# A change to a kernel

A Trainium2 kernel in Tile. Each change is traced through the code before it is run; then its result is given, and at the end why.

## The inputs

From the reference program:

~~~python
D_MODEL = 1024
BATCH = 1
SEQ = 2048
DEPTH = 1
HEAD_DIM = 64
A_HEADS = 6
A_WIDTH = A_HEADS * HEAD_DIM
DILATED_PATTERNS = ((128, 1), (512, 4), (2048, 16))
B_HEADS = 6
B_NOPE = 64
B_ROPE = 32
B_VDIM = 64
Q_RANK = 192
KV_RANK = 128
B_WIDTH = B_HEADS * B_VDIM
ROPE_THETA = 10000.0
QBLOCK = 128
C_GROUPS = 4
C_GROUP_DIM = 64
C_WIDTH = C_GROUPS * C_GROUP_DIM
CHUNK = 128
MIX_WIDTH = A_WIDTH + B_WIDTH + C_WIDTH
D_FF = 4 * D_MODEL
ALPHA = (2 * DEPTH) ** 0.25
BETA = (8 * DEPTH) ** -0.25
EPS = 1e-5
NEG_INF = -1e30
OFF_CQ = 3 * A_WIDTH
OFF_CKV = OFF_CQ + Q_RANK
OFF_KPE = OFF_CKV + KV_RANK
OFF_U = OFF_KPE + B_ROPE
OFF_V = OFF_U + C_WIDTH
P_IN = OFF_V + C_WIDTH
kernel_name = 'hybrid_dilated_mla_sgu_deepnorm_encoder'
_first_inputs = setup_inputs
_narrow_inputs = setup_inputs
~~~

The reference program's inputs, by name, type and shape:

~~~text
x: float32 [1, 2048, 1024]
w_in: float32 [1, 1024, 2016]
q_norm: float32 [1, 192]
w_q_up: float32 [1, 192, 576]
kv_norm: float32 [1, 128]
w_kv_up: float32 [1, 128, 768]
sgu_ln_g: float32 [1, 256]
sgu_ln_b: float32 [1, 256]
sgu_w: float32 [1, 4, 128, 128]
sgu_b: float32 [1, 4, 128]
mix_norm: float32 [1, 1024]
w_out: float32 [1, 1024, 1024]
ln1_g: float32 [1, 1024]
ln1_b: float32 [1, 1024]
w_ff1: float32 [1, 1024, 4096]
b_ff1: float32 [1, 4096]
w_ff2: float32 [1, 4096, 1024]
b_ff2: float32 [1, 1024]
ln2_g: float32 [1, 1024]
ln2_b: float32 [1, 1024]
~~~

## The kernel

This version passes the check below. Parts that the changes do not touch are left out, as marked.

~~~python
import math
from contextlib import ExitStack
import numpy as np
import concourse.bass as bass
import concourse.tile as tile
from concourse import mybir
from concourse._compat import with_exitstack
from concourse.masks import make_identity
F32 = mybir.dt.float32
F32R = mybir.dt.float32r
AF = mybir.ActivationFunctionType
ALU = mybir.AluOpType
AX = mybir.AxisListType
PSUM = bass.MemoryType.PSUM
DRAM = bass.MemoryType.DRAM
S = 2048
DM = 1024
DFF = 4096
P = 128
NH = 6
HD = 64
EPS = 1e-5
ALPHA = 2.0 ** 0.25
TB = 512
NB = S // TB
NT = S // P
KD = DM // P
SLOPES = [float(np.float32(2.0 ** (-8.0 * (i + 1) / NH))) for i in range(NH)]
DILS = (1, 4, 16)
BIG = 1e30
def f(ap):
    return ap.bitcast(F32)
@with_exitstack
def hybrid_layer(ctx: ExitStack, tc: tile.TileContext, a):
    nc = tc.nc
    act, dve, pool, pe, sp = nc.scalar, nc.vector, nc.gpsimd, nc.tensor, nc.sync
    cpool = ctx.enter_context(tc.tile_pool(name="const", bufs=1))
    dpool = ctx.enter_context(tc.tile_pool(name="scratch", bufs=1, space=DRAM))
    ident = cpool.tile([P, P], F32, name="ident")
    make_identity(nc, ident)
    ones = cpool.tile([P, 2], F32, name="ones")
# ... lines 42 to 62 stand in the diff
        pe.matmul(ps, wh, xl, start=False, stop=last)
    def rstd(sp_pool, out, var, n, scale, tag):
        t = sp_pool.tile([P, 16], F32, tag=tag, name=tag)
        dve.tensor_scalar(t[:, :n], var, scale, EPS, ALU.mult, ALU.add)
        pool.tensor_tensor(out, t[:, :n], mhalf[:, :n], op=ALU.pow)
    def bcast(ap, n=P):
        return ap.to_broadcast([n, ap.shape[-1]])
    def projection():
        with ExitStack() as es:
            wp = es.enter_context(tc.tile_pool(name="p1w", bufs=2))
            xp = es.enter_context(tc.tile_pool(name="p1x", bufs=2))
            up = es.enter_context(tc.tile_pool(name="p1u", bufs=1))
            op = es.enter_context(tc.tile_pool(name="p1o", bufs=2))
            pp = es.enter_context(tc.tile_pool(name="p1p", bufs=6, space=PSUM))
            p2 = es.enter_context(tc.tile_pool(name="p1q", bufs=1, space=PSUM))
            wsh = up.tile([P, 4, P], F32R, name="wsh")
            wsl = up.tile([P, 4, P], F32R, name="wsl")
            lng = up.tile([P, 256], F32, name="lng")
            lnb = up.tile([P, 256], F32, name="lnb")
            bs = up.tile([P, 4], F32, name="bs")
            gains = up.tile([P, 3], F32, name="gains")
# ... lines 84 to 88 left out
                wsr = wp.tile([P, 4, P], F32, tag="wmr", name="wsr")
# ... lines 90 to 92 left out
            def load_x(b):
                xh = xp.tile([P, KD, TB], F32R, tag="xh", name=f"xh{b}")
                xl = xp.tile([P, KD, TB], F32R, tag="xl", name=f"xl{b}")
                for q in range(4):
                    xr = xp.tile([P, 2, TB], F32, tag="xr", name=f"xr{b}_{q}")
                    dma(xr, a["xT"][:, 2 * q:2 * q + 2, b * TB:(b + 1) * TB])
                    act.copy(xh[:, 2 * q:2 * q + 2], xr)
                    dve.tensor_tensor(xl[:, 2 * q:2 * q + 2], xr, f(xh[:, 2 * q:2 * q + 2]), op=ALU.subtract)
                return xh, xl
            def load_wf(nm, src, w=1024, two=False):
                wr = wp.tile([P, 1024], F32, tag="wfr", name=f"wfr{nm}")
                if two:
                    dma(wr[0:64, :w], src)
                    dma(wr[64:128, :w], src)
                else:
                    dma(wr[:, :w], src)
                wh = wp.tile([P, 1024], F32R, tag="wfh", name=f"wfh{nm}", bufs=3)
                wl = wp.tile([P, 1024], F32R, tag="wfl", name=f"wfl{nm}", bufs=3)
                act.copy(wh[:, :w], wr[:, :w])
                pool.tensor_tensor(wl[:, :w], wr[:, :w], f(wh[:, :w]), op=ALU.subtract)
                return wh, wl
            def load_wm(nm, w):
                wh = wp.tile([P, KD, 512], F32R, tag="wmh", name=f"wmh_{nm}", bufs=1)
                wl = wp.tile([P, KD, 512], F32R, tag="wml", name=f"wml_{nm}", bufs=1)
                for k in range(KD):
                    wr = wp.tile([P, 512], F32, tag="wmr", name=f"wmr_{nm}{k}")
                    dma(wr[:, :w], a[nm][:, k])
# ... lines 120 to 132 stand in the diff
                def feature(i, b, xb, w):
                    tb = slice(b * TB, (b + 1) * TB)
                    ps = pp.tile([P, TB], F32, tag="mm", name=f"psf{i}_{b}")
                    for k in range(KD):
# ... lines 137 to 150 stand in the diff
                        ws.append(load_wf("0", a["wf"][0]))
                    xs.append(load_x(b))
                    if b == 2 * hf:
                        for i in (1, 2):
                            ws.append(load_wf(f"{i}", a["wf"][i]))
                    sq = [feature(i, b, xs[-1], ws[i]) for i in range(3)]
                    for t in range(4):
                        col = (b % 2) * 4 + t
                        tk = slice(t * P, (t + 1) * P)
                        pe.matmul(ssq[:, 0, col:col + 1], sq[0][:, tk], ones[:, 0:1], start=True, stop=False)
                        pe.matmul(ssq[:, 0, col:col + 1], sq[1][0:64, tk], ones[0:64, 0:1], start=False, stop=True)
                        pe.matmul(ssq[:, 1, col:col + 1], sq[2][:, tk], ones[:, 0:1], start=True, stop=True)
                rr = op.tile([P, 2, 8], F32, tag="rr", name=f"rr{hf}")
                for g, n in ((0, 192), (1, 128)):
                    rstd(op, rr[:, g], ssq[:, g], 8, 1.0 / n, f"rst{g}")
                    dma(r_d[hf][g:g + 1, :].rearrange("o (n p) -> (o p) n", p=P), rr[:, g])
# ... lines 167 to 169 left out
                U = up.tile([P, 8, 256], F32, tag="U", name=f"U{hf}")
                V = up.tile([P, 8, 256], F32, tag="V", name=f"V{hf}")
                mv = op.tile([P, 8, 2], F32, tag="mv", name=f"mv{hf}")
                for i in range(8):
                    xb, tk = xs[i // 4], slice((i % 4) * P, (i % 4 + 1) * P)
                    ps = pp.tile([P, TB], F32, tag="mm", name=f"psuv{hf}_{i}")
# ... lines 176 to 182 left out
                def gate_norm():
# ... lines 184 to 187 left out
                    for j in range(8):
                        dve.tensor_scalar(V[:, j], V[:, j], mv[:, j, 0:1], rv[:, j:j + 1], ALU.subtract, ALU.mult)
                        dve.tensor_tensor(V[:, j], V[:, j], lng, op=ALU.mult)
                        pool.tensor_tensor(V[:, j], V[:, j], lnb, op=ALU.add)
                    for j in range(0, 8, 2):
                        act.copy(vh[:, j:j + 2], V[:, j:j + 2])
                        pool.tensor_tensor(vl[:, j:j + 2], V[:, j:j + 2], f(vh[:, j:j + 2]), op=ALU.subtract)
                    return vh, vl
                def gate_mix(vh, vl):
                    for g in range(4):
                        gs = slice(g * 64, (g + 1) * 64)
                        ps = pp.tile([P, TB], F32, tag="mm", name=f"psc{hf}_{g}")
                        pv = ps.rearrange("p (n c) -> p n c", c=64)
                        mm3(pv, wsh[:, g], wsl[:, g], vh[:, :, gs], vl[:, :, gs], True, True)
                        dve.scalar_tensor_tensor(U[:, :, gs], pv, bs[:, g:g + 1], U[:, :, gs], ALU.add, ALU.mult)
                    sc = op.tile([P, 8], F32, tag="sc", name=f"sc{hf}")
                    for j in range(8):
                        jk = op.tile([P, TB], F32, tag="rb", name=f"jk{hf}_{j}")
                        dve.tensor_tensor_reduce(jk[:, :256], U[:, j], U[:, j], 1.0, 0.0, ALU.mult, ALU.add, sc[:, j:j + 1])
                    rc = op.tile([P, 8], F32, tag="rc", name=f"rc{hf}")
                    rstd(op, rc, sc, 8, 1.0 / 256, "rst1")
                    for j in range(8):
                        dve.tensor_scalar(U[:, j], U[:, j], rc[:, j:j + 1], None, ALU.mult)
                def gate_out():
                    for ft in range(2):
                        for q in range(2):
# ... lines 214 to 306 stand in the diff
                        feature(i, 2 * hf + b, xs[b], w)
                    if i == 3:
                        cn = norm_latents()
# ... lines 310 to 316 stand in the diff
                        gate_out()
                wh, wl = load_wm("wva", 384)
                for i in range(8):
                    xb, tk = xs[i // 4], slice((i % 4) * P, (i % 4 + 1) * P)
# ... lines 321 to 331 stand in the diff
        kp = es.enter_context(tc.tile_pool(name="mk", bufs=1))
        qp = es.enter_context(tc.tile_pool(name="mq", bufs=3))
        ep = es.enter_context(tc.tile_pool(name="me", bufs=3))
        fp = es.enter_context(tc.tile_pool(name="mf", bufs=1))
        dp = es.enter_context(tc.tile_pool(name="md", bufs=3, space=DRAM))
        p_av = es.enter_context(tc.tile_pool(name="mav", bufs=1, space=PSUM))
# ... lines 338 to 362 stand in the diff
        def max_to(s, lim):
            kh = K[s["h"] % 2][0]
            while s["c"] < lim:
                c = s["c"]
                qt, kc = c // 4, c % 4
                ps = p_mx.tile([P, TB], F32, tag="mx", name=f"mx{s['h']}_{s['b']}_{c}")
                pe.matmul(ps, s["QH"][0:96, qt * P:(qt + 1) * P], kh[0:96, kc * TB:(kc + 1) * TB], start=True, stop=True)
                dve.tensor_reduce(s["m16"][:, qt, kc:kc + 1], ps, AX.X, ALU.max)
                s["c"] = c + 1
                if c == 15:
                    m4 = qp.tile([P, 4], F32R, tag="m4", name=f"m4{s['h']}_{s['b']}")
                    dve.tensor_reduce(m4, s["m16"], AX.X, ALU.max, negate=True)
                    mr = dp.tile([1, TB], F32, tag="mr", name=f"mr{s['h']}_{s['b']}")
                    dma(mr.rearrange("o (n p) -> (o p) n", p=P), f(m4))
                    dma(f(s["QH"][96:97, :]), mr)
        def score(s, kt):
            h, b = s["h"], s["b"]
            kk = slice(kt * P, (kt + 1) * P)
            kh, kl = K[h % 2]
            nm = f"{h}_{b}_{kt}"
            if kt == 0:
                s["ac"] = p_ac.tile([P, TB], F32, tag="ac", name=f"ac{nm}")
            st = p_st.tile([P, TB], F32, tag="st", name=f"st{nm}")
            pe.matmul(st, kl[0:96, kk], s["QH"][0:96], start=True, stop=False)
            pe.matmul(st, kh[0:96, kk], s["QL"][0:96], start=False, stop=False)
            pe.matmul(st, kh[0:97, kk], s["QH"][0:97], start=False, stop=True)
            pr = ep.tile([P, TB], F32, tag="pr", name=f"pr{nm}")
# ... lines 390 to 408 left out
        def finish(s):
# ... lines 410 to 412 left out
            act.copy(acs, s["ac"])
            a1 = fp.tile([64, TB], F32, tag="a1", name=f"a1{nm}")
            act.copy(a1, s["av"][64:128])
            y = fp.tile([64, TB], F32, tag="y", name=f"y{nm}", bufs=2)
            dve.tensor_tensor(y, s["av"][0:64], a1, op=ALU.add)
            rc = fp.tile([P, 4], F32, tag="rc", name=f"rc{nm}")
            rb = fp.tile([64, TB], F32, tag="rbc", name=f"rbc{nm}", bufs=2)
            def den():
# ... lines 421 to 426 left out
                dma(rb, bcast(rd, 64))
            def store():
                pool.tensor_tensor(y, y, rb, op=ALU.mult)
                r0 = (h % 2) * 64
                dma(y_d[3 + h // 2][r0:r0 + 64, b * TB:(b + 1) * TB], y)
            due.append([2, den])
            due.append([6, store])
        def tick():
            for e in due:
                e[0] -= 1
# ... lines 437 to 447 stand in the diff
            cur = ahead.pop(i)
            nxt = None
            for kt in range(NT):
                queue.append(score(cur, kt))
                if i == 0:
# ... lines 453 to 464 stand in the diff
                yield
        for e in queue:
            value(*e)
            tick()
        while due:
            tick()
    def dilated(es, p_st, p_mx):
        qp = es.enter_context(tc.tile_pool(name="aq", bufs=2))
        ep = es.enter_context(tc.tile_pool(name="ae", bufs=3))
        fp = es.enter_context(tc.tile_pool(name="af", bufs=1))
        dp = es.enter_context(tc.tile_pool(name="ad", bufs=2, space=DRAM))
        p_av = es.enter_context(tc.tile_pool(name="aav", bufs=1, space=PSUM))
        D = fp.tile([P, 256], F32, name="D")
        dma(D, a["dist"])
        def prep(h):
            hp, o = h // 2, (h % 2) * 64
            rows = slice(o, o + 64)
            s = dict(h=h)
            QA = qp.tile([P, S], F32R, tag="QA", name=f"QA{h}")
# ... lines 484 to 509 stand in the diff
        def tok(ap, d, r, i0, n):
            if d == 1:
                return ap[:, i0:i0 + n]
            return ap[:, r + i0 * d:r + (i0 + n - 1) * d + 1:d]
        def tiles(p):
            d = DILS[p]
            L = S // d
            out = []
            for r in range(d):
                for n in range(L // P):
                    w0, w1 = max(0, n * P - 64), min(L, n * P + 192)
                    out.append((r, n, w0, w1 - w0, w0 - (n * P - 64)))
            return out
        units = []
        for p in range(3):
            ts_ = tiles(p)
            g = 4 if p == 2 else 2
            for u in range(0, len(ts_), g):
                units.append((p, ts_[u:u + g], u))
        NU = len(units)
        def max_to(s, lim):
            while s["u"] < lim:
                u = s["u"]
                p, tl, base = units[u]
                d = DILS[p]
                ps = p_mx.tile([P, TB], F32, tag="mx", name=f"amx{s['h']}_{u}")
                pitch = TB // len(tl)
                for j, (r, n, w0, w, o) in enumerate(tl):
                    pe.matmul(ps[:, j * pitch:j * pitch + w], tok(s["QA"][0:64], d, r, n * P, P),
                              tok(s["KA"][0:64], d, r, w0, w), start=True, stop=True)
                for j, (r, n, w0, w, o) in enumerate(tl):
                    col = {0: n, 1: n * 4 + r, 2: r}[p]
                    jk = ep.tile([P, 256], F32, tag="jk", name=f"jk{s['h']}_{u}_{j}", bufs=1)
                    dve.tensor_tensor_reduce(jk[:, :w], ps[:, j * pitch:j * pitch + w], s["bias"][p][:, o:o + w],
                                             1.0, -3e38, ALU.add, ALU.max, s["mc"][:, p, col:col + 1])
                s["u"] = u + 1
                if s["u"] == NU:
                    max_done(s)
        def max_done(s):
# ... lines 549 to 555 left out
            mm = qp.tile([P, 16], F32R, tag="mm", name=f"mm{h}")
# ... lines 557 to 568 left out
        def av_parts(p, tl):
            out = []
            for j, (r, n, w0, w, o) in enumerate(tl):
                if p == 0:
                    a0 = w0
                    while a0 < w0 + w:
                        bk = (a0 + 64) // TB
                        a1 = min(w0 + w, (bk + 1) * TB - 64)
                        out.append((bk, a0 - (bk * TB - 64), j, a0 - w0, a1 - a0))
                        a0 = a1
                elif p == 1:
                    out.append((r, w0, j, 0, w))
                else:
                    out.append((r // 4, (r % 4) * P, j, 0, w))
            return out
        sched = []
        for u, (p, tl, base) in enumerate(units):
            for part in av_parts(p, tl):
                sched.append((u, p) + part)
        first, last = {}, {}
        for i, e in enumerate(sched):
            first.setdefault((e[1], e[2]), i)
            last[(e[1], e[2])] = i
        def score(s, u):
            p, tl, base = units[u]
            d = DILS[p]
            h = s["h"]
            pitch = TB // len(tl)
            nm = f"{h}_{u}"
            st = p_st.tile([P, TB], F32, tag="st", name=f"ast{nm}")
            for j, (r, n, w0, w, o) in enumerate(tl):
                cs_ = slice(j * pitch, j * pitch + w)
# ... lines 601 to 607 stand in the diff
                rng = [(0, TB)]
                dve.tensor_tensor(tt.rearrange("p (j w) -> p j w", w=P), st.rearrange("p (j w) -> p j w", w=P),
                                  b[:, None, 64:192].to_broadcast([P, 4, P]), op=ALU.add)
            elif ws == [256, 256]:
                rng = [(0, TB)]
                dve.tensor_tensor(tt.rearrange("p (j w) -> p j w", w=256), st.rearrange("p (j w) -> p j w", w=256),
                                  b[:, None, :].to_broadcast([P, 2, 256]), op=ALU.add)
            else:
                rng = []
                for j, (r, n, w0, w, o) in enumerate(tl):
                    rng.append((j * pitch, j * pitch + w))
                    dve.tensor_tensor(tt[:, j * pitch:j * pitch + w], st[:, j * pitch:j * pitch + w], b[:, o:o + w], op=ALU.add)
                if ws[0] == 256:
                    rng = [(0, pitch + ws[1])]
            for x0, x1 in rng:
                act.activation(pr[:, x0:x1], tt[:, x0:x1], AF.Exp, scale=0.125)
            return pr
        def value(s, u, pr):
            h = s["h"]
            for i, (uu, p, bk, c0, j, x0, w) in enumerate(sched):
                if uu != u:
                    continue
                key = (p, bk)
# ... lines 631 to 637 stand in the diff
                    if p == 0:
                        t0 = max(0, bk * TB - 64)
                        t1 = min(S, bk * TB + 448)
                        act.copy(acc[:, t0:t1], src[0:65, t0 - (bk * TB - 64):t1 - (bk * TB - 64)])
                    elif p == 1:
                        dst = tok(acc, 4, bk, 0, 512)
                        dve.tensor_tensor(dst, src[0:65], dst, op=ALU.add)
                    else:
                        dst = acc.rearrange("p (i r) -> p r i", r=16)[:, 4 * bk:4 * bk + 4, :]
                        dve.tensor_tensor(dst, src[0:65].rearrange("p (r i) -> p r i", r=4), dst, op=ALU.add)
        def finish(s):
            h, acc = s["h"], s["acc"]
            dd = dp.tile([1, S], F32, tag="dd", name=f"dd{h}")
            dma(dd, acc[64:65, :])
            dc = fp.tile([P, 16], F32, tag="dc", name=f"dc{h}")
            dma(dc, dd.rearrange("o (p r) -> (o p) r", p=P))
            rc = fp.tile([P, 16], F32, tag="rc", name=f"arc{h}")
            rd = dp.tile([1, S], F32, tag="rd", name=f"ard{h}")
# ... lines 656 to 658 left out
            def store(q):
                rb = fp.tile([64, TB], F32, tag="rb", name=f"arb{h}_{q}", bufs=2)
                qs = slice(q * TB, (q + 1) * TB)
                dma(rb, bcast(rd[:, qs], 64))
                pool.tensor_tensor(acc[0:64, qs], acc[0:64, qs], rb, op=ALU.mult)
                r0 = (h % 2) * 64
                dma(y_d[h // 2][r0:r0 + 64, qs], acc[0:64, qs])
            due.append([2, inv])
# ... lines 667 to 673 stand in the diff
        while due:
            tick()
        yield
        yield
        for h in range(NH):
            nxt = None
# ... lines 680 to 696 stand in the diff
            tick()
    def attention():
        with ExitStack() as es:
            p_st = es.enter_context(tc.tile_pool(name="ast", bufs=3, space=PSUM))
            p_mx = es.enter_context(tc.tile_pool(name="amx", bufs=2, space=PSUM))
# ... lines 702 to 721 left out
        act.activation(t, t, AF.Identity, bias=nb, scale=r)
        pool.tensor_tensor(t, t, g, op=ALU.mult)
        eng_b.tensor_tensor(t, t, b, op=ALU.add)
    def out_projection():
        with ExitStack() as es:
            wp = es.enter_context(tc.tile_pool(name="ow", bufs=1))
            yp = es.enter_context(tc.tile_pool(name="oy", bufs=2))
            tp = es.enter_context(tc.tile_pool(name="ot", bufs=2))
            pp = es.enter_context(tc.tile_pool(name="op", bufs=2, space=PSUM))
            p1 = es.enter_context(tc.tile_pool(name="op1", bufs=1, space=PSUM))
# ... lines 732 to 742 left out
            def load_y(b):
# ... lines 744 to 746 left out
                for g, ks in enumerate(((0, 1, 2), (3, 4, 5), (6, 7))):
                    sq = []
# ... lines 749 to 756 left out
                            q = yp.tile([P, TB], F32, tag="sq", name=f"osq{b}_{k}", bufs=3)
# ... lines 758 to 767 left out
            for b in range(NB):
# ... lines 769 to 772 left out
                for t in range(4):
                    row = b * TB + t * P
                    tk = slice(t * P, (t + 1) * P)
                    xt = tp.tile([P, DM], F32, tag="xt", name=f"xt{b}_{t}")
                    dma(xt, a["x"][row:row + P, :])
                    for n in range(2):
                        cs_ = slice(n * 512, (n + 1) * 512)
# ... lines 780 to 790 left out
    def feed_forward():
        NCH = DFF // 256
        with ExitStack() as es:
            cp = es.enter_context(tc.tile_pool(name="fc", bufs=1))
            wp = es.enter_context(tc.tile_pool(name="fw", bufs=2))
            hp = es.enter_context(tc.tile_pool(name="fh", bufs=4))
            tp = es.enter_context(tc.tile_pool(name="ft", bufs=2))
            p1 = es.enter_context(tc.tile_pool(name="fp1", bufs=4, space=PSUM))
# ... lines 799 to 806 left out
            for hf in range(2):
# ... lines 808 to 810 left out
                for b in range(2):
                    for k in range(KD):
                        pt = p1.tile([P, TB], F32, tag="p1", name=f"pt{hf}_{b}_{k}")
                        for j in range(4):
                            pe.transpose(pt[:, j * P:(j + 1) * P], acc[:, 4 * b + j, k * P:(k + 1) * P], ident)
                        cs_ = slice(b * TB, (b + 1) * TB)
# ... lines 817 to 824 left out
                for c in range(NCH):
                    hid, w2 = [], []
                    for j in range(2):
                        ft = 2 * c + j
# ... lines 829 to 843 left out
                        hl = hp.tile([P, 1024], F32R, tag="hl", name=f"hl{nm}")
                        for b in range(2):
                            cs_ = slice(b * TB, (b + 1) * TB)
# ... lines 847 to 849 left out
                            rl = tp.tile([P, TB], F32, tag="rl", name=f"rl{nm}_{b}")
# ... lines 851 to 869 left out
        for t, src in s(locals()):
# ... lines 871 to 880 left out
        for t, dst in s(locals()):
# ... lines 882 to 892 left out
    kt = lambda m: c(m.reshape(KD, P, -1).transpose(1, 0, 2))
# ... lines 894 to 897 left out
    wkv = n["w_kv_up"][0].reshape(128, NH, 2, HD)
# ... lines 899 to 904 left out
    co, si = np.cos(ang).astype(np.float32).T, np.sin(ang).astype(np.float32).T
# ... lines 906 to 910 left out
        wq0=c(wq[:128]), wq1=c(wq[128:]), wkv=c(np.concatenate([wkv[:, :, 0].reshape(128, 384), wkv[:, :, 1].reshape(128, 384)], axis=1)),
# ... lines 912 to 914 left out
        w1=c(n["w_ff1"][0].reshape(KD, P, DFF // P, P).transpose(2, 1, 0, 3)), b_ff1T=c(n["b_ff1"][0].reshape(DFF // P, P).T),
# ... lines 916 to 931 left out
~~~

## The check

Each version is built for the chip and then run in the instruction-level simulator with its race detector on. The run must end, and the outputs must be finite and agree with the reference within bounds. A version can fail by a data race, a semaphore race, a deadlock, NaN or inf, wrong values, a read of memory that it has not written, or a refusal by the build. The simulator fills memory that was never written with NaN and refuses most reads of bytes that still belong to an earlier tile. Tile gives a tile its slot at its first write; tiles of one tag take their slots in the order in which the code first writes them, while other ready work may be reordered; a deadlock over slots is found when the kernel is built.

## Change 1, to the kernel above

~~~diff
--- before.py
+++ after.py
@@ -42,21 +42,22 @@
     pool.memset(ones, 1.0)
     mhalf = cpool.tile([P, 16], F32, name="mhalf")
     pool.memset(mhalf, -0.5)
-    dt_ = lambda shape, nm, dt=F32R: dpool.tile(shape, dt, name=nm)
-    c_d = [dt_([P, S], f"c_d{i}", F32) for i in range(3)]
-    r_d = [dt_([2, S // 2], f"r_d{i}", F32) for i in range(2)]
-    qa_d = [[dt_([P, S], f"qa_d{i}{x}") for x in "hl"] for i in range(3)]
-    ka_d = [[dt_([P, S], f"ka_d{i}{x}") for x in "hl"] for i in range(3)]
-    va_d = dt_([S, NH, 66], "va_d", F32)
-    qn_d = [[dt_([P, S], f"qn_d{i}{x}") for x in "hl"] for i in range(3)]
-    qp_d = [[dt_([P, S], f"qp_d{i}{x}") for x in "hl"] for i in range(2)]
-    kn_d = [[dt_([P, S], f"kn_d{i}{x}") for x in "hl"] for i in range(3)]
-    kp_d = [dt_([32, S], f"kp_d{x}") for x in "hl"]
-    vv_d = dt_([NH, P, NT, P], "vv_d")
-    y_d = [dt_([P, S], f"y_d{i}", F32) for i in range(8)]
-    x1_d = [dt_([S // 2, DM], f"x1_d{i}", F32) for i in range(2)]
+    dt_ = lambda shape, nm: dpool.tile(shape, F32, name=nm)
+    r_d = [dt_([2, S // 2], f"r_d{i}") for i in range(2)]
+    qa_d = [dt_([P, S], f"qa_d{i}") for i in range(3)]
+    ka_d = [dt_([P, S], f"ka_d{i}") for i in range(3)]
+    va_d = dt_([S, NH, 66], "va_d")
+    qn_d = [dt_([P, S], f"qn_d{i}") for i in range(3)]
+    kn_d = [dt_([P, S], f"kn_d{i}") for i in range(3)]
+    qp_d = [dt_([P, S], f"qp_d{i}") for i in range(2)]
+    kp_d = dt_([32, S], "kp_d")
+    vb_d = dt_([3, P, NT, P], "vb_d")
+    y_d = [dt_([P, S], f"y_d{i}") for i in range(8)]
+    x1_d = [dt_([S // 2, DM], f"x1_d{i}") for i in range(2)]
     def dma(out, in_):
         sp.dma_start(f(out) if out.dtype == F32R else out, f(in_) if in_.dtype == F32R else in_)
+    def put(out, in_):
+        act.dma_start(f(out) if out.dtype == F32R else out, f(in_) if in_.dtype == F32R else in_)
     def mm3(ps, wh, wl, xh, xl, first, last):
         pe.matmul(ps, wh, xh, start=first, stop=False)
         pe.matmul(ps, wl, xh, start=False, stop=False)
@@ -120,13 +121,10 @@
                     act.copy(wh[:, k, :w], wr[:, :w])
                     pool.tensor_tensor(wl[:, k, :w], wr[:, :w], f(wh[:, k, :w]), op=ALU.subtract)
                 return wh, wl
-            def spill(src, dst, nm, rows=P):
-                sh = op.tile([P, TB], F32R, tag="sh", name=f"sh{nm}", bufs=3)
-                sl = op.tile([P, TB], F32R, tag="sl", name=f"sl{nm}", bufs=3)
-                act.copy(sh[:rows], src)
-                dve.tensor_tensor(sl[:rows], src, f(sh[:rows]), op=ALU.subtract)
-                dma(dst[0], sh[:rows])
-                dma(dst[1], sl[:rows])
+            def spill(src, dst, nm):
+                st = op.tile([P, TB], F32, tag="st", name=f"sp{nm}", bufs=4)
+                act.copy(st, src)
+                put(dst, st)
             for hf in range(2):
                 xs = []
                 ssq = p2.tile([P, 2, 8], F32, tag="ssq", name=f"ssq{hf}")
@@ -137,14 +135,14 @@
                         kc = slice(k * P, (k + 1) * P)
                         mm3(ps, w[0][:, kc], w[1][:, kc], xb[0][:, k], xb[1][:, k], k == 0, k == KD - 1)
                     if i < 3:
-                        st = op.tile([P, TB], F32, tag="st", name=f"st{i}_{b}")
+                        st = craw[:, i, (b % 2) * TB:(b % 2 + 1) * TB]
                         act.copy(st, ps)
-                        dma(c_d[i][:, tb], st)
-                        sq = op.tile([P, TB], F32, tag="sh", name=f"sq{i}_{b}", bufs=3)
+                        sq = op.tile([P, TB], F32, tag="st", name=f"sq{i}_{b}", bufs=4)
                         dve.tensor_tensor(sq, st, st, op=ALU.mult)
                         return sq
                     d = qa_d[i - 3] if i < 6 else ka_d[i - 6]
-                    spill(ps, (d[0][:, tb], d[1][:, tb]), f"f{i}_{b}")
+                    spill(ps, d[:, tb], f"f{i}_{b}")
+                craw = up.tile([P, 3, 1024], F32, tag="craw", name=f"craw{hf}")
                 ws = []
                 for b in (2 * hf, 2 * hf + 1):
                     if b == 2 * hf:
@@ -214,93 +212,84 @@
                             pt = pp.tile([P, TB], F32, tag="mm", name=f"pst{hf}_{ft}{q}")
                             for j in range(4):
                                 pe.transpose(pt[:, j * P:(j + 1) * P], U[:, 4 * q + j, ft * P:(ft + 1) * P], ident)
-                            st = op.tile([P, TB], F32, tag="st", name=f"sty{hf}_{ft}{q}")
-                            act.copy(st, pt)
-                            dma(y_d[6 + ft][:, (2 * hf + q) * TB:(2 * hf + q + 1) * TB], st)
+                            spill(pt, y_d[6 + ft][:, (2 * hf + q) * TB:(2 * hf + q + 1) * TB], f"y{hf}_{ft}{q}")
                 def norm_latents():
                     cn = [wp.tile([P, 4, 1024], F32R, tag=t, name=f"cn{t}{hf}", bufs=1) for t in ("wmh", "wml")]
-                    for i in range(3):
-                        for b in range(2):
-                            tb = slice((2 * hf + b) * TB, (2 * hf + b + 1) * TB)
-                            lb = slice(b * TB, (b + 1) * TB)
-                            cr = op.tile([P, TB], F32, tag="st", name=f"cr{i}_{hf}{b}")
-                            rb = op.tile([P, TB], F32, tag="rb", name=f"rb{i}_{hf}{b}")
-                            if i == 1:
-                                dma(cr[0:64], c_d[i][0:64, tb])
-                                dma(cr[64:128], c_d[i][0:64, tb])
-                            else:
-                                dma(cr, c_d[i][:, tb])
-                            g = 1 if i == 2 else 0
+                    for b in range(2):
+                        lb = slice(b * TB, (b + 1) * TB)
+                        for g, tiles in ((0, (0, 1)), (1, (2,))):
+                            rb = op.tile([P, TB], F32, tag="rb", name=f"rb{hf}{b}{g}")
                             dma(rb, bcast(r_d[hf][g:g + 1, lb]))
-                            dve.scalar_tensor_tensor(cr, cr, gains[:, i:i + 1], rb, ALU.mult, ALU.mult)
-                            h = cn[0][:, i, lb]
-                            act.copy(h, cr)
-                            if i == 1:
-                                pool.tensor_tensor(h[64:128], cr[64:128], f(h[64:128]), op=ALU.subtract)
-                            else:
-                                pool.tensor_tensor(cn[1][:, i, lb], cr, f(h), op=ALU.subtract)
+                            for i in tiles:
+                                h = cn[0][:, i, lb]
+                                if i == 1:
+                                    cr = op.tile([P, TB], F32, tag="c1", name=f"c1{hf}{b}", bufs=1)
+                                    dve.tensor_copy(cr[64:128], craw[0:64, 1, lb])
+                                    dve.tensor_copy(cr[0:64], craw[0:64, 1, lb])
+                                else:
+                                    cr = craw[:, i, lb]
+                                dve.scalar_tensor_tensor(cr, cr, gains[:, i:i + 1], rb, ALU.mult, ALU.mult)
+                                act.copy(h, cr)
+                                if i == 1:
+                                    pool.tensor_tensor(h[64:128], cr[64:128], f(h[64:128]), op=ALU.subtract)
+                                else:
+                                    pool.tensor_tensor(cn[1][:, i, lb], cr, f(h), op=ALU.subtract)
                     return cn
+                def tables(b):
+                    tb = slice((2 * hf + b) * TB, (2 * hf + b + 1) * TB)
+                    cs = [wp.tile([P, TB], F32, tag="wmr", name=f"tb{x}{hf}{b}") for x in "cs"]
+                    for x in range(2):
+                        dma(cs[x], a["cs"][x][:, tb])
+                    return cs
                 def rotate(pe_, sw, rows, b, dst, nm, cs):
-                    co, si = cs
-                    t1 = op.tile([P, TB], F32, tag="st", name=f"rt1{nm}")
-                    t2 = op.tile([P, TB], F32, tag="rb", name=f"rt2{nm}")
+                    t1 = op.tile([P, TB], F32, tag="st", name=f"rt1{nm}", bufs=4)
+                    t2 = op.tile([P, TB], F32, tag="st", name=f"rt2{nm}", bufs=4)
+                    tb = slice((2 * hf + b) * TB, (2 * hf + b + 1) * TB)
+                    dve.tensor_tensor(t1[:rows], pe_, cs[0][:rows], op=ALU.mult)
+                    dve.tensor_tensor(t2[:rows], sw, cs[1][:rows], op=ALU.mult)
+                    dve.tensor_tensor(t1[:rows], t1[:rows], t2[:rows], op=ALU.add)
+                    dma(dst[0:rows, tb], t1[:rows])
+                def up_weights():
+                    return (load_wf(f"q0_{hf}", a["wq0"], 768), load_wf(f"q1_{hf}", a["wq1"], 768, two=True),
+                            load_wf(f"kv_{hf}", a["wkv"], 768))
+                def up_project(cn, ws, b):
+                    w0, w1, w2 = ws
                     tb = slice((2 * hf + b) * TB, (2 * hf + b + 1) * TB)
                     lb = slice(b * TB, (b + 1) * TB)
-                    dve.tensor_tensor(t1[:rows], pe_, co[:rows], op=ALU.mult)
-                    dve.tensor_tensor(t2[:rows], sw, si[:rows], op=ALU.mult)
-                    pool.tensor_tensor(t1[:rows], t1[:rows], t2[:rows], op=ALU.add)
-                    sh = op.tile([P, TB], F32R, tag="sh", name=f"rh{nm}", bufs=3)
-                    sl = op.tile([P, TB], F32R, tag="sl", name=f"rl{nm}", bufs=3)
-                    act.copy(sh[:rows], t1[:rows])
-                    pool.tensor_tensor(sl[:rows], t1[:rows], f(sh[:rows]), op=ALU.subtract)
-                    dma(dst[0][0:rows, tb], sh[:rows])
-                    dma(dst[1][0:rows, tb], sl[:rows])
-                def up_project(cn):
-                    w0 = load_wf(f"q0_{hf}", a["wq0"], 768)
-                    w1 = load_wf(f"q1_{hf}", a["wq1"], 768, two=True)
-                    w2 = load_wf(f"kv_{hf}", a["wkv"], 768)
-                    for b in range(2):
-                        tb = slice((2 * hf + b) * TB, (2 * hf + b + 1) * TB)
-                        cs = [op.tile([P, TB], F32, tag=f"tb{x}", name=f"tb{x}{hf}{b}", bufs=1) for x in "cs"]
-                        for x in range(2):
-                            dma(cs[x], a["cs"][x][:, tb])
-                        lb = slice(b * TB, (b + 1) * TB)
-                        kr = op.tile([P, TB], F32, tag="rb", name=f"kr{hf}{b}")
-                        sw = op.tile([P, TB], F32, tag="st", name=f"ks{hf}{b}")
-                        dma(kr[0:32], c_d[1][64:96, tb])
-                        dma(sw[0:32], c_d[1][96:128, tb])
-                        rotate(kr[0:32], sw[0:32], 32, b, kp_d, f"k{hf}{b}", cs)
-                        prev = None
-                        for i in range(6):
-                            ps = pp.tile([P, TB], F32, tag="mm", name=f"psq{hf}{b}_{i}")
-                            hc = slice(i * P, (i + 1) * P)
-                            mm3(ps, w0[0][:, hc], w0[1][:, hc], cn[0][:, 0, lb], cn[1][:, 0, lb], True, False)
-                            pe.matmul(ps, w1[0][:, hc], cn[0][:, 1, lb], start=False, stop=False)
-                            pe.matmul(ps, w1[1][0:64, hc], cn[0][0:64, 1, lb], start=False, stop=True)
-                            if i < 3:
-                                spill(ps, (qn_d[i][0][:, tb], qn_d[i][1][:, tb]), f"q{hf}{b}_{i}")
-                            elif i == 3:
-                                prev = ps
-                            elif i == 4:
-                                rotate(prev, ps, P, b, qp_d[0], f"qa{hf}{b}", cs)
-                            else:
-                                rotate(ps[0:64], ps[64:128], 64, b, qp_d[1], f"qb{hf}{b}", cs)
-                        for i in range(3):
-                            ps = pp.tile([P, TB], F32, tag="mm", name=f"psk{hf}{b}_{i}")
-                            hc = slice(i * P, (i + 1) * P)
-                            mm3(ps, w2[0][:, hc], w2[1][:, hc], cn[0][:, 2, lb], cn[1][:, 2, lb], True, True)
-                            spill(ps, (kn_d[i][0][:, tb], kn_d[i][1][:, tb]), f"k{hf}{b}_{i}")
-                        for t in range(4):
-                            tk = slice(b * TB + t * P, b * TB + (t + 1) * P)
-                            ps = pp.tile([P, TB], F32, tag="mm", name=f"psv{hf}{b}_{t}")
-                            mm3(ps[:, :384], cn[0][:, 2, tk], cn[1][:, 2, tk], w2[0][:, 384:768], w2[1][:, 384:768], True, True)
-                            pv = ps[:, :384].rearrange("p (h c) -> p h c", c=HD)
-                            vt = wp.tile([P, NH, P], F32R, tag="wfr", name=f"vt{hf}{b}_{t}")
-                            act.copy(vt[:, :, 0:HD], pv)
-                            dve.tensor_tensor(vt[:, :, HD:P], pv, f(vt[:, :, 0:HD]), op=ALU.subtract)
-                            i = (2 * hf + b) * 4 + t
-                            dma(vv_d[:, :, i].rearrange("h p c -> p h c"), vt)
-                cn = None
+                    cs = tables(b)
+                    prev = None
+                    for i in range(6):
+                        ps = pp.tile([P, TB], F32, tag="mm", name=f"psq{hf}{b}_{i}")
+                        hc = slice(i * P, (i + 1) * P)
+                        mm3(ps, w0[0][:, hc], w0[1][:, hc], cn[0][:, 0, lb], cn[1][:, 0, lb], True, False)
+                        pe.matmul(ps, w1[0][:, hc], cn[0][:, 1, lb], start=False, stop=False)
+                        pe.matmul(ps, w1[1][0:64, hc], cn[0][0:64, 1, lb], start=False, stop=True)
+                        if i < 3:
+                            spill(ps, qn_d[i][:, tb], f"q{hf}{b}_{i}")
+                        elif i == 3:
+                            prev = ps
+                        elif i == 4:
+                            rotate(prev, ps, P, b, qp_d[0], f"qa{hf}{b}", cs)
+                        else:
+                            rotate(ps[0:64], ps[64:128], 64, b, qp_d[1], f"qb{hf}{b}", cs)
+                    kr = op.tile([P, TB], F32, tag="st", name=f"kr{hf}{b}", bufs=4)
+                    dve.tensor_copy(kr[0:32], craw[64:96, 1, lb])
+                    ks = op.tile([P, TB], F32, tag="st", name=f"ks{hf}{b}", bufs=4)
+                    dve.tensor_copy(ks[0:32], craw[96:128, 1, lb])
+                    rotate(kr[0:32], ks[0:32], 32, b, kp_d, f"k{hf}{b}", cs)
+                    for i in range(3):
+                        ps = pp.tile([P, TB], F32, tag="mm", name=f"psk{hf}{b}_{i}")
+                        hc = slice(i * P, (i + 1) * P)
+                        mm3(ps, w2[0][:, hc], w2[1][:, hc], cn[0][:, 2, lb], cn[1][:, 2, lb], True, True)
+                        spill(ps, kn_d[i][:, tb], f"k{hf}{b}_{i}")
+                    for t in range(4):
+                        tk = slice(b * TB + t * P, b * TB + (t + 1) * P)
+                        ps = pp.tile([P, TB], F32, tag="mm", name=f"psv{hf}{b}_{t}")
+                        mm3(ps[:, :384], cn[0][:, 2, tk], cn[1][:, 2, tk], w2[0][:, 384:768], w2[1][:, 384:768], True, True)
+                        st = op.tile([P, TB], F32, tag="st", name=f"spv{hf}{b}_{t}", bufs=4)
+                        act.copy(st[:, :384], ps[:, :384])
+                        i = (2 * hf + b) * 4 + t
+                        put(vb_d[:, :, i].rearrange("h p c -> p h c"), st[:, :384].rearrange("p (h c) -> p h c", c=P))
                 for i in range(3, 9):
                     w = load_wf(f"{hf}_{i}", a["wf"][i])
                     for b in range(2):
@@ -310,7 +299,9 @@
                     elif i == 4:
                         vhl = gate_norm()
                     elif i == 5:
-                        up_project(cn)
+                        uw = up_weights()
+                        up_project(cn, uw, 0)
+                        up_project(cn, uw, 1)
                     elif i == 6:
                         gate_mix(*vhl)
                     elif i == 7:
@@ -321,11 +312,11 @@
                     ps = pp.tile([P, TB], F32, tag="mm", name=f"psva{hf}_{i}")
                     for k in range(KD):
                         mm3(ps[:, :384], xb[0][:, k, tk], xb[1][:, k, tk], wh[:, k, :384], wl[:, k, :384], k == 0, k == KD - 1)
-                    va = op.tile([P, NH, 66], F32, tag="st", name=f"stva{hf}_{i}")
+                    va = op.tile([P, NH, 66], F32, tag="st", name=f"stva{hf}_{i}", bufs=4)
                     pool.memset(va[:, :, 64:66], 1.0)
-                    dve.tensor_copy(va[:, :, 0:64], ps[:, :384].rearrange("p (h c) -> p h c", c=HD))
+                    act.copy(va[:, :, 0:64], ps[:, :384].rearrange("p (h c) -> p h c", c=HD))
                     t0 = hf * 1024 + i * P
-                    dma(va_d[t0:t0 + P], va)
+                    put(va_d[t0:t0 + P], va)
     def latent(es, p_st, p_mx):
         SC = 96.0 ** -0.5
         LAG = 2
@@ -338,25 +329,43 @@
         p_ac = es.enter_context(tc.tile_pool(name="mac", bufs=1, space=PSUM))
         K = [[kp.tile([97, S], F32R, name=f"K{x}{i}") for x in "HL"] for i in range(2)]
         VV = {}
-        def load_k(h, rope=False):
-            for x in range(2):
-                t = K[h % 2][x]
-                dma(t[0:64], kn_d[h // 2][x][(h % 2) * 64:(h % 2) * 64 + 64, :])
-                if rope:
-                    dma(t[64:96], kp_d[x])
-            if rope:
-                pool.memset(f(K[h % 2][0][96:97]), 1.0)
-        def load_v(h):
-            VV[h] = kp.tile([P, NT, P], F32R, tag="VV", name=f"VV{h}", bufs=2)
-            dma(VV[h], vv_d[h])
+        vraw = {}
+        def split_k(t, rows, raw, c):
+            act.copy(t[0][rows, c], raw[rows])
+            dve.tensor_tensor(t[1][rows, c], raw[rows], f(t[0][rows, c]), op=ALU.subtract)
+        def load_k(h, b):
+            tb = slice(b * TB, (b + 1) * TB)
+            raw = qp.tile([96, TB], F32, tag="raw", name=f"kr{h}_{b}", bufs=2)
+            dma(raw[0:64], kn_d[h // 2][(h % 2) * 64:(h % 2) * 64 + 64, tb])
+            rows = slice(0, 64)
+            if h < 2:
+                dma(raw[64:96], kp_d[:, tb])
+                rows = slice(0, 96)
+                if b == 0:
+                    pool.memset(f(K[h][0][96:97]), 1.0)
+            return lambda: split_k(K[h % 2], rows, raw, tb)
+        def load_v(h, c):
+            if c == 0:
+                VV[h] = kp.tile([P, NT, P], F32R, tag="VV", name=f"VV{h}", bufs=2)
+            raw = kp.tile([P, 8, 64], F32, tag="vraw", name=f"vraw{h}_{c}")
+            t = slice(8 * c, 8 * c + 8)
+            dma(raw, vb_d[h // 2][:, t, (h % 2) * 64:(h % 2) * 64 + 64])
+            def split():
+                act.copy(VV[h][:, t, 0:64], raw)
+                dve.tensor_tensor(VV[h][:, t, 64:128], raw, f(VV[h][:, t, 0:64]), op=ALU.subtract)
+            return split
         def load_q(h, b):
             tb = slice(b * TB, (b + 1) * TB)
             s = dict(h=h, b=b)
-            for x in range(2):
-                t = qp.tile([97, TB], F32R, tag=f"Q{x}", name=f"Q{x}{h}_{b}")
-                dma(t[0:64], qn_d[h // 2][x][(h % 2) * 64:(h % 2) * 64 + 64, tb])
-                dma(t[64:96], qp_d[h // 4][x][(h % 4) * 32:(h % 4) * 32 + 32, tb])
-                s["Q" + "HL"[x]] = t
+            raw = qp.tile([96, TB], F32, tag="raw", name=f"qr{h}_{b}", bufs=2)
+            dma(raw[0:64], qn_d[h // 2][(h % 2) * 64:(h % 2) * 64 + 64, tb])
+            dma(raw[64:96], qp_d[h // 4][(h % 4) * 32:(h % 4) * 32 + 32, tb])
+            for x in "HL":
+                s["Q" + x] = qp.tile([97, TB], F32R, tag=f"Q{x}", name=f"Q{x}{h}_{b}")
+            def split():
+                act.copy(s["QH"][0:96], raw)
+                dve.tensor_tensor(s["QL"][0:96], raw, f(s["QH"][0:96]), op=ALU.subtract)
+            s["split"] = split
             s["m16"] = qp.tile([P, 4, 4], F32, tag="m16", name=f"m16{h}_{b}")
             s["c"] = 0
             return s
@@ -437,11 +446,19 @@
             while due and due[0][0] <= 0:
                 due.pop(0)[1]()
         steps = [(h, b) for h in range(NH) for b in range(NB)]
-        load_k(0, True)
-        ahead = {0: load_q(*steps[0]), 1: load_q(*steps[1])}
-        load_v(0)
-        load_k(1, True)
+        ahead = {}
+        for i in range(2):
+            ahead[i] = load_q(*steps[i])
+            if i == 0:
+                ks = [load_k(0, 0), load_k(0, 1)]
+            ahead[i]["split"]()
+        for b in range(NB):
+            if b >= 2:
+                ks.append(load_k(0, b))
+            ks[b]()
         max_to(ahead[0], 16)
+        for c in range(2):
+            load_v(0, c)()
         yield
         queue = []
         for i, (h, b) in enumerate(steps):
@@ -453,12 +470,19 @@
                     max_to(ahead[1], min(16, (kt + 1) * 2))
                 if kt == 0 and i + 2 < len(steps):
                     nxt = ahead[i + 2] = load_q(*steps[i + 2])
-                if kt == 4 and b == 0 and 1 <= h + 1 < NH:
-                    if h > 0:
-                        load_k(h + 1)
-                    load_v(h + 1)
-                if nxt is not None and kt >= 2:
-                    max_to(nxt, min(16, ((kt - 1) * 16 + 12) // 13))
+                if kt == 2 and nxt is not None:
+                    nxt["split"]()
+                if b < 2 and h + 1 < NH:
+                    if kt in (4, 8):
+                        kfn = load_k(h + 1, 2 * b + (kt == 8))
+                    if kt in (7, 11):
+                        kfn()
+                    if kt == 12:
+                        vfn = load_v(h + 1, b)
+                    if kt == 15:
+                        vfn()
+                if nxt is not None and kt >= 3:
+                    max_to(nxt, min(16, ((kt - 2) * 16 + 12) // 13))
                 if len(queue) > LAG:
                     value(*queue.pop(0))
                 tick()
@@ -484,26 +508,46 @@
             QB = qp.tile([65, S], F32R, tag="QB", name=f"QB{h}")
             KA = qp.tile([P, S], F32R, tag="KA", name=f"KA{h}")
             KB = qp.tile([65, S], F32R, tag="KB", name=f"KB{h}", bufs=1)
-            dma(QA[0:64], qa_d[hp][0][rows])
-            dma(KA[0:64], ka_d[hp][0][rows])
-            dma(QA[64:128], qa_d[hp][0][rows])
-            dma(KA[64:128], ka_d[hp][1][rows])
-            dma(QB[0:64], qa_d[hp][1][rows])
-            dma(KB[0:64], ka_d[hp][0][rows])
-            pool.memset(f(KB[64:65]), 1.0)
             s.update(QA=QA, QB=QB, KA=KA, KB=KB, V=[], bias=[])
-            for p, d in enumerate(DILS):
-                bt = qp.tile([P, 256], F32, tag=f"bias{p}", name=f"bias{h}_{p}")
-                pool.tensor_scalar(bt, D, -8.0 * SLOPES[h] * d, None, ALU.mult)
-                s["bias"].append(bt)
-                v = qp.tile([P, d, NT // d, 66], F32, tag=f"v{p}", name=f"v{h}_{p}")
+            def load(c, fns):
+                cs_ = slice(c * TB, (c + 1) * TB)
+                qr = qp.tile([P, TB], F32, tag="qr", name=f"aqr{h}_{c}")
+                kr = qp.tile([P, TB], F32, tag="kr", name=f"akr{h}_{c}")
+                for j in range(2):
+                    dma(qr[64 * j:64 * j + 64], qa_d[hp][rows, cs_])
+                    dma(kr[64 * j:64 * j + 64], ka_d[hp][rows, cs_])
+                def split():
+                    act.copy(QA[:, cs_], qr)
+                    act.copy(KA[:, cs_], kr)
+                    dve.tensor_copy(KB[0:64, cs_], kr[0:64])
+                    dve.tensor_tensor(QB[0:64, cs_], qr[0:64], f(QA[0:64, cs_]), op=ALU.subtract)
+                    dve.tensor_tensor(KA[64:128, cs_], kr[64:128], f(KA[64:128, cs_]), op=ALU.subtract)
+                return split
+            fns = {}
+            s["parts"] = []
+            for c in range(4):
+                s["parts"].append(lambda c=c: fns.__setitem__(c, load(c, fns)))
+                if c >= 1:
+                    s["parts"].append(lambda c=c: fns[c - 1]())
+            s["parts"].append(lambda: fns[3]())
+            def rest():
+                pool.memset(f(KB[64:65]), 1.0)
+                for p, d in enumerate(DILS):
+                    bt = qp.tile([P, 256], F32, tag=f"bias{p}", name=f"bias{h}_{p}")
+                    pool.tensor_scalar(bt, D, -8.0 * SLOPES[h] * d, None, ALU.mult)
+                    s["bias"].append(bt)
+            s["parts"].insert(0, rest)
+            def values(p):
+                d = DILS[p]
+                v = qp.tile([P, d, NT // d, 66], F32, tag=f"v{p}", name=f"v{h}_{p}", bufs=1)
                 src = va_d[:, h].rearrange("(n p r) c -> p r n c", r=d, p=P)
                 for r in range(d if d == 4 else 1):
                     if d == 16:
                         dma(v[:, :, 0], src[:, :, 0])
                     else:
                         dma(v[:, r], src[:, r])
-                s["V"].append(v.rearrange("p r n c -> p (r n) c"))
+                s["V"].append(v.rearrange("p r n c -> p (r n) c")[:, :, 0:65])
+            s["values"] = values
             s["mc"] = qp.tile([P, 3, 16], F32, tag="mc", name=f"mc{h}")
             s["u"] = 0
             return s
@@ -601,7 +645,7 @@
                 pe.matmul(st[:, cs_], tok(s["KA"], d, r, n * P, P), tok(s["QA"], d, r, w0, w), start=True, stop=False)
                 pe.matmul(st[:, cs_], tok(s["KB"], d, r, n * P, P), tok(s["QB"], d, r, w0, w), start=False, stop=True)
             tt = ep.tile([P, TB], F32, tag="tt", name=f"tt{nm}", bufs=2)
-            pr = ep.tile([P, TB], F32, tag="pr", name=f"apr{nm}")
+            pr = ep.tile([P, TB], F32, tag="pr", name=f"apr{nm}", bufs=2)
             b = s["bias"][p]
             ws = [e[3] for e in tl]
             if p == 2:
@@ -631,7 +675,7 @@
                 pitch = TB // len(units[u][1])
                 if first[key] == i:
                     s[key] = p_av.tile([66, TB], F32, tag="av", name=f"aav{h}_{p}_{bk}")
-                pe.matmul(s[key][0:65, c0:c0 + w], s["V"][p][:, units[u][2] + j, 0:65], pr[:, j * pitch + x0:j * pitch + x0 + w],
+                pe.matmul(s[key][0:65, c0:c0 + w], s["V"][p][:, units[u][2] + j], pr[:, j * pitch + x0:j * pitch + x0 + w],
                           start=(first[key] == i), stop=(last[key] == i), skip_group_check=True)
                 if last[key] == i:
                     src, acc = s[key], s["acc"]
@@ -667,7 +711,9 @@
             for q in range(4):
                 due.append([4 + q, lambda q=q: store(q)])
         cur = prep(0)
-        yield
+        for e in cur["parts"]:
+            e()
+            yield
         for u in range(0, NU, 2):
             max_to(cur, u + 2)
             yield
@@ -680,17 +726,27 @@
             cur["acc"] = fp.tile([65, S], F32, tag="acc", name=f"acc{h}", bufs=1)
             pend = []
             for u in range(NU):
+                p = units[u][0]
+                if len(cur["V"]) <= p:
+                    cur["values"](p)
                 if u == 1 and h + 1 < NH:
                     nxt = prep(h + 1)
                 pend.append((u, score(cur, u)))
-                if nxt is not None and u >= 2:
-                    max_to(nxt, min(NU, (u - 1) * 3 // 2 + 1))
+                if nxt is not None:
+                    if nxt["parts"]:
+                        nxt["parts"].pop(0)()
+                        if nxt["parts"]:
+                            nxt["parts"].pop(0)()
+                    else:
+                        max_to(nxt, min(NU, (u - 5) * 2))
                 if len(pend) > 1:
                     e = pend.pop(0)
                     value(cur, *e)
                 tick()
                 yield
             value(cur, *pend[0])
+            if nxt is not None:
+                max_to(nxt, NU)
             finish(cur)
             cur = nxt
         while due:
~~~

### Trace

1. Hunks in order.
 - Scratch: `c_d` is gone, q/k/v scratch becomes one F32 copy each, and `put` issues DMAs from the scalar queue.
 - `spill`: one copy into tag `st`, `bufs=4`.
 - `feature`: i < 3 lands in `craw` [P,3,1024].
 - `norm_latents`, `tables`, `rotate`, `up_project`: latents come from `craw`, tables use tag `wmr`.
 - `va`: copied by `act`, stored by `put`.
 - Latent: `raw`, `vraw`, deferred splits, new prologue.
 - Dilated `prep`: `qr`/`kr` chunks, `parts`, `rest`, `values` with `bufs=1`.
 - `pr` goes to 2 slots, `V` is pre-sliced, the main loop has a new schedule.

2. Scratch shapes. The store `vb_d[:, :, i]` as p h c takes `st[:, :384]` as 3 x 128. The read `vb_d[h // 2][:, t, (h % 2) * 64:...]` picks head h at column 64h. These agree. `kp_d` gets 32 rows and `qp_d[1]` rows 0:64, all that is read of it.

3. `craw`. Is row group 1 spoiled before the rope copies? `norm_latents` scales `craw` in place only for i = 0 and 2. For i = 1 it scales the separate `c1` tile, so `craw[64:96, 1]` and `craw[96:128, 1]` are still raw. Each of the three features writes all 128 partitions for both values of b, so nothing unwritten is read. DVE copies 0→64, 64→0 and 96→0 have one input each.

4. Tag `st`, 4 slots. The three `sq` tiles live together. In the rope of k, `kr`, `ks`, `t1`, `t2` fit in the four, and earlier holders leave through DMAs or a DVE add that need none of these. The `wmr` pair is held through one `up_project`, and no other `wmr` user is traced inside it. That fits.

5. Projection space. Growth is craw 12288 + st 4096 + c1 2048, less sh/sl 12288 and the two tables 4096, which is +2048 B. The printed tiles sum as xp 73728, wp 69632, up about 34880, op about 15000, const about 608: 193848 B. The declarations of `vh`/`vl` are left out. At 8192 B each the sum is about 210232, under about 208 KiB. The exact total cannot be formed.

6. Latent prologue, tag `raw`, 2 slots. First writes go qr0_0, kr0_0, kr0_1, qr0_1. kr0_1 needs the split of qr0_0, which depends only on its own DMA. qr0_1 needs the slot of kr0_0, freed by `ks[0]()`, traced after `ahead[1]["split"]()`. Does that close a cycle? The K split waits only on kr0_0, so it is ready work and may go ahead of the blocked Q split. No cycle.

7. Latent steady state. `load_k(h + 1, 2 * b + (kt == 8))` with b = 0, 1 gives chunks 0..3, split by b = 1, kt = 11. The first max for (h+1, 0) is at b = 2, kt = 3. Limits run kt = 3 → 28//13 = 2 up to kt = 15 → 220//13 = 16. Rope rows and row 96 are written for h < 2 and persist.

8. Dilated values. `values(p)` runs at u = 0, 8, 16. With one slot each, the previous head's readers were all traced earlier. Score u+1 precedes value u, which needs two `pr` slots, and two exist. Attention space changes by about +2+4+8−12.4−2 KiB, nearly nothing.

9. Dilated `parts`: rest, L0, L1, S0, L2, S1, L3, S2, S3. For the next head they pop two a unit: u=1 rest,L0; u=2 L1,S0; u=3 L2,S1; u=4 L3,S2; u=5 S3. Maxima begin at u=6, limit (u−5)*2.

10. What does `split` wait for? It holds `dve.tensor_copy(KB[0:64, cs_], kr[0:64])`. `KB` is declared `bufs=1`. The current head's `KB` is read in every `score(cur, u)` through u = NU−1, and NU = 8+8+4 = 20. So the next head's first `KB` write (the memset in `rest`) cannot take its slot before the current head's score 19.

11. `kr` has two slots (pool `aq`, bufs=2). Chunks 0 and 1 fill them, and each is released only after all its readers, the blocked `KB` copy among them. L2 therefore waits for score 19 of the current head, so KA chunk 2 (tokens 1024..1535) is missing until then. In the old code `KB` was filled by its own DMA straight from scratch and held nothing else.

12. Which next-head maxima need chunk 2? Unit 2 ends at key 832. Unit 3 has n=6,7; n=7 covers keys 832..1088 and needs chunk 2. `max_to(nxt, 4)` traces unit 3 at u=7. Its n=6 matmul may claim an `mx` slot, which is then kept. Unit 4, n=8, traced at u=8, reads keys from 960 to 1216 and cannot even make its first write.

13. Is that only a delay? `p_mx` and tag `mx` are shared by both branches, with 2 slots, and first writes follow code order. Every latent `mx` tile traced after dilated unit 4 waits behind it. A latent step's QH row 96 comes from those maxima through `m4` and `mr`. The score of that step reads `s["QH"][0:97]` and its first matmuls claim tag `st`, shared with dilated `st` (3 slots). Latent scores that cannot finish hold slots and stall later `st` tiles, dilated score 19 included.

14. Do such scores fall before score 19? Latent has 24*16 = 384 yields and the dilated main loop 120, about 3.2 to 1. The driver in `attention` is left out, but shared pools and two generators point to interleaving. From u=8 to score 19 are 11 yields, about 35 latent yields. Maxima for step i+2 are traced in step i, and its first score is at most about 29 yields after kt=3. At that ratio at least three blocked latent scores would normally precede score 19. The loop: score 19 → `st` order → latent score → row 96 → `mx` order → unit 4 → KA chunk 2 → `kr` slot → KB copy → `KB` slot → score 19.

15. Remaining places. `QA`, `QB`, `KA` have two slots, so they cause no wait. In head 0's prologue no earlier `KB` holder exists, so parts run freely. The rewritten hi/lo rows (QA hi twice, KA hi/lo, KB hi, QB lo) match the old layout.

16. Weighing. Arithmetic, layouts and first reads hold. The new coupling of `kr` release to the single-slot `KB` closes a slot cycle through the shared `mx` and `st` tags. It does not depend on data, and the build would meet it before any simulation. Uncertainty lies in the unseen interleaving ratio and the unseen space total. The forecast is a deadlock over slots.

Verdict before the run: it deadlocks (chance of passing: 21 in 100).

### Result

The version deadlocked.

~~~text
DeadlockException: Deadlock detected!
Tile KB1_4958 (needed by I-4969, InstMemset from kernel.py::534) is waiting for a slot of tag 'KB' of pool 'aq' (bufs=1); all of that tag's slots are held by KB0_3452.
Tile bias2_2_6617 (needed by I-6618, InstTensorScalarPtr from kernel.py::537) is waiting for a slot of tag 'bias2' of pool 'aq' (bufs=2); all of that tag's slots are held by bias0_2_3459, bias1_2_4974.
Tile v1_2_7891 (needed by I-7892, InstDMACopy from kernel.py::58) is waiting for a slot of tag 'v2' of pool 'aq' (bufs=1); all of that tag's slots are held by v0_2_6219.
Tile akr1_2_5137 (needed by I-5139, InstDMACopy from kernel.py::58) is waiting for a slot of tag 'kr' of pool 'aq' (bufs=2); all of that tag's slots are held by akr1_0_4977, akr1_1_5057.
Tile QA2_6598 (needed by I-6702, InstTensorCopy from kernel.py::520) is waiting for a slot of tag 'QA' of pool 'aq' (bufs=2); all of that tag's slots are held by QA0_3449, QA1_4955.
Tile aqr2_2_6786 (needed by I-6788, InstDMACopy from kernel.py::58) is waiting for a slot of tag 'qr' of pool 'aq' (bufs=2); all of that tag's slots are held by aqr2_0_6619, aqr2_1_6696.
Tile bias3_0_8285 (needed by I-8286, InstTensorScalarPtr from kernel.py::537) is waiting for a slot of tag 'bias0' of pool 'aq' (bufs=2); all of that tag's slots are held by bias1_0_4970, bias2_0_6613.
Tile vraw3_1_7486 (needed by I-7487, InstDMACopy from kernel.py::58) is waiting for a slot of tag 'vraw' of pool 'mk' (bufs=1); all of that tag's slots are held by vraw3_0_7008.
Tile v2_0_8206 (needed by I-8207, InstDMACopy from kernel.py::58) is waiting for a slot of tag 'v0' of pool 'aq' (bufs=1); all of that tag's slots are held by v1_0_6534.
Tile VV3_7007 (needed by I-7090, InstTensorCopy from kernel.py::354) is waiting for a slot of tag 'VV' of pool 'mk' (bufs=2); all of that tag's slots are held by VV1_3757, VV2_5256.
[cut]
~~~

## Trying a fix

Steps 10 to 15 found this. The `KB` line is the root: `KB1_4958` waits for `KB0_3452`. The `kr` line is the link of step 11: `akr1_2_5137` waits for `akr1_0_4977` and `akr1_1_5057`, which the blocked `KB` copies hold. The message is cut before any `mx` or `st` line.

~~~diff
--- before.py
+++ after.py
@@ -520,5 +520,5 @@
                     act.copy(QA[:, cs_], qr)
                     act.copy(KA[:, cs_], kr)
-                    dve.tensor_copy(KB[0:64, cs_], kr[0:64])
+                    dve.tensor_copy(KB[0:64, cs_], f(KA[0:64, cs_]))
                     dve.tensor_tensor(QB[0:64, cs_], qr[0:64], f(QA[0:64, cs_]), op=ALU.subtract)
                     dve.tensor_tensor(KA[64:128, cs_], kr[64:128], f(KA[64:128, cs_]), op=ALU.subtract)
~~~

`kr` is now read only for `KA`, which has two slots, so chunks 2 and 3 load and the maxima run while `KB` waits for score 19. The copy reads `KA` rows 0:64, already rounded and kept through the head's scores, so `KB` keeps its value. The patch adds no tile or space. The risks are a second fault hidden so far and the attention space total, which left-out tiles keep uncertain. No other wait on later code shows in the printed tags. Chance of passing: 76 in 100.

The patched version passed the check.

The pass confirms that freeing `kr` from `KB` ends the deadlock; the route through `mx` and `st` in steps 13 and 14, which rests partly on the left-out driver, was not tested alone. "No other wait on later code" is false: `kr0_1` waits for the split of `qr0_0` and `qr0_1` waits for `ks[0]()`, both traced later, harmlessly. The patch cures the fault for the check, was not run on a chip, and gives up only the copy's independence from `KA`. A second `KB` slot would also break the link, for 8192 B; whether that fits was not tried.

## Why change 1 failed

The rule that decides the case is the one stated with the check: a tile gets its slot at its first write, and first writes of one tag go in code order. With it goes that a staging tile keeps its slot until its last reader has run. Before change 1, `KB` also had `bufs=1`, but its own DMA from scratch filled it and no staging tile depended on it.

On a chip. The build stops while the instructions are being ordered, so no program exists and nothing reaches a chip.

The trace in hindsight. Steps 10 and 11 decided it. In step 15, "`QA`, `QB`, `KA` have two slots, so they cause no wait" goes too far: `QA2_6598` waits for a slot held by `QA0_3449` and `QA1_4955`, a follow-on of the same block. Steps 13 and 14 rested partly on the left-out driver in `attention`, and the printed message does not confirm their route. The patched version leaves the projection code and the latent branch as change 1 wrote them, so its pass settles the open space total of step 5 and bears out step 6 on the `raw` prologue.

To carry over. When a prefetch is changed to go through a rotating staging tag, list every reader of the staging tile and check whether any of them writes a tile whose slots are all held by tiles that the current iteration still reads. Then follow what the missing chunk holds up, also in tags shared with another interleaved branch.
